# A change to a kernel

A Trainium2 kernel in Tile. Each change is traced through the code before it is run; then its result is given, and at the end why.

## The inputs

From the reference program:

~~~python
D_MODEL = 1024
BATCH = 1
SEQ = 1024
DEPTH = 1
GLA_HEADS = 4
GLA_DK = D_MODEL // 2 // GLA_HEADS
GLA_DV = D_MODEL // GLA_HEADS
GLA_RANK = 16
GLA_GATE_NORM = 16.0
GDN_HEADS = 8
GDN_DK = D_MODEL // GDN_HEADS
GDN_DV = D_MODEL // GDN_HEADS
CONV_K = 4
CHUNK = 64
D_FF = 4 * D_MODEL
EPS = 1e-6
GLA_QK = GLA_HEADS * GLA_DK
GLA_V = GLA_HEADS * GLA_DV
GDN_QK = GDN_HEADS * GDN_DK
GDN_V = GDN_HEADS * GDN_DV
GDN_CONV_DIM = 2 * GDN_QK + GDN_V
IN_WIDTHS = (GLA_QK, GLA_QK, GLA_V, GLA_V, GLA_RANK,
             GDN_CONV_DIM, GDN_V, GDN_HEADS, GDN_HEADS,
             D_MODEL, D_MODEL)
IN_DIM = 2 * GLA_QK + 2 * GLA_V + GLA_RANK + GDN_CONV_DIM + GDN_V + 2 * GDN_HEADS + 2 * D_MODEL
kernel_name = 'hybrid_gla_gdn_gated_merge_block'
_drawn_inputs = setup_inputs
def setup_inputs(seed: int = 0) -> dict:
    key = jax.random.key(seed)
    ks = jax.random.split(key, 24)
    L, D = DEPTH, D_MODEL
    f32 = jnp.float32
    def nrm(k, shape, scale):
        return jax.random.normal(k, shape, f32) * scale
    def gain(k, n):
        return 1.0 + 0.02 * jax.random.normal(k, (L, n), f32)
    dt = jnp.exp(jax.random.uniform(ks[13], (L, GDN_HEADS), f32, np.log(1e-3), np.log(1e-1)))
    return {
        'x': jax.random.normal(ks[0], (BATCH, SEQ, D), f32),
        'c': jax.random.normal(ks[1], (BATCH, D), f32),
        'ada_w': nrm(ks[2], (L, D, 6 * D), D ** -0.5),
        'ada_b': nrm(ks[3], (L, 6 * D), 0.02),
        'pre_mix_w': gain(ks[4], D),
        'post_mix_w': gain(ks[5], D),
        'pre_mlp_w': gain(ks[6], D),
        'post_mlp_w': gain(ks[7], D),
        'w_in': nrm(ks[8], (L, D, IN_DIM), D ** -0.5),
        'gla_w_lr': nrm(ks[9], (L, GLA_RANK, GLA_QK), GLA_RANK ** -0.5),
        'gla_b_lr': nrm(ks[10], (L, GLA_QK), 0.1),
        'gla_onorm_w': gain(ks[11], GLA_DV),
        'gdn_conv_w': nrm(ks[12], (L, CONV_K, GDN_CONV_DIM), CONV_K ** -0.5),
        'gdn_a_log': jnp.log(jax.random.uniform(ks[14], (L, GDN_HEADS), f32, 1.0, 16.0)),
        'gdn_dt_bias': dt + jnp.log(-jnp.expm1(-dt)),
        'gdn_onorm_w': gain(ks[15], GDN_DV),
        'w_branch_gla': nrm(ks[16], (L, GLA_V, D), GLA_V ** -0.5),
        'w_branch_gdn': nrm(ks[17], (L, GDN_V, D), GDN_V ** -0.5),
        'w_out': nrm(ks[18], (L, D, D), D ** -0.5),
        'mlp_w1': nrm(ks[19], (L, D, D_FF), D ** -0.5),
        'mlp_w2': nrm(ks[20], (L, D_FF, D), D_FF ** -0.5),
    }
def setup_inputs(seed=0):
    import zlib
    import numpy as np
    out = dict(_drawn_inputs(seed))
    spreads = {}
    factors = {'pre_mix_w': 3.241,
     'post_mix_w': 4.996,
     'pre_mlp_w': 19.06,
     'post_mlp_w': 24.034,
     'gla_onorm_w': 31.208,
     'gdn_onorm_w': 32.409,
     'gla_b_lr': 3.012}
    for name, (base, spread) in spreads.items():
        noise = np.random.default_rng([zlib.crc32(name.encode()), seed]).standard_normal(out[name].shape)
        drawn = base * np.exp(spread * noise) if base else spread * noise
        out[name] = __import__('jax').numpy.asarray(drawn.astype(out[name].dtype))
    for name, factor in factors.items():
        out[name] = (out[name] * factor).astype(out[name].dtype)
    return out
~~~

## The kernel

This version passes the check below. Parts that the changes do not touch are left out, as marked.

~~~python
from contextlib import ExitStack, nullcontext
import concourse.bass as bass
import concourse.tile as tile
from concourse import mybir
from concourse.masks import make_identity
from concourse._compat import with_exitstack
F32 = mybir.dt.float32
F32R = mybir.dt.float32r
I32 = mybir.dt.int32
U32 = mybir.dt.uint32
AF = mybir.ActivationFunctionType
ALU = mybir.AluOpType
PSUM = bass.MemoryType.PSUM
DRAM = bass.MemoryType.DRAM
D = 1024
S = 1024
NT = 8
EPS = 1e-6
C_AQ, C_AK, C_AV, C_AG, C_LR = 0, 512, 1024, 2048, 3072
C_DQ, C_DK, C_DV, C_DG, C_BETA, C_DA, C_MA, C_MD = 3088, 4112, 5136, 6160, 7184, 7192, 7200, 8224
N4, NWT, NHD, NSL = 30, 8, 4, 2
class InOrder:
    def __init__(self, tc, engine):
        self.tc, self.engine, self.strict, self.last = tc, engine, False, None
    def __getattr__(self, name):
        fn = getattr(self.engine, name)
        if not self.strict:
            return fn
        def call(*args, **kw):
            with self.tc.issue_after(self.last) if self.last else nullcontext():
                r = fn(*args, **kw)
            self.last = r.ins
            return r
        return call
@with_exitstack
def block_kernel(ctx: ExitStack, tc: tile.TileContext, x, c, ada_w, ada_b, pre_mix_w, post_mix_w,
# ... lines 37 to 41 left out
    w_out, mlp_w1, mlp_w2, out = w_out[0], mlp_w1[0], mlp_w2[0], out[0]
    cp = ctx.enter_context(tc.tile_pool(name="cp", bufs=1))
    sm = ctx.enter_context(tc.tile_pool(name="sm", bufs=3))
    w4 = ctx.enter_context(tc.tile_pool(name="w4", bufs=1))
    rp = ctx.enter_context(tc.tile_pool(name="rp", bufs=2))
    pm = ctx.enter_context(tc.tile_pool(name="pm", bufs=2, space=PSUM))
    pa = ctx.enter_context(tc.tile_pool(name="pa", bufs=4, space=PSUM))
    dr = ctx.enter_context(tc.tile_pool(name="dr", bufs=1, space=DRAM))
    V, A, G, T = engines = [InOrder(tc, e) for e in (nc.vector, nc.scalar, nc.gpsimd, nc.tensor)]
    DMA, ST = nc.sync, nc.scalar
    uid, last = [0], {}
    def nm(p):
        uid[0] += 1
        return f"{p}{uid[0]}"
    tag_bufs = {"w4": N4, "wt": NWT, "hd": NHD, "sl": NSL}
    def t4(shape=(128, 1024), dt=F32, p="t", tag="w4"):
        return w4.tile(list(shape), dt, tag=tag, name=nm(p), bufs=tag_bufs[tag])
    def pmt():
        return pm.tile([128, 1024], F32, tag="pm", name=nm("pm"))
    def pat(shape=(128, 512)):
        return pa.tile(list(shape), F32, tag="pa", name=nm("pa"))
    def dump(name, src, dst=None):
        if dbg and name in dbg:
            DMA.dma_start(dbg[name] if dst is None else dst(dbg[name]), src)
    def rsqrt(v, n):
        if n == 64:
            r, t = t4((128, n), p="rs"), t4((128, n), p="rt")
        else:
            r, t = small(n, "rs"), small(n, "rt")
        V.tensor_scalar(t.bitcast(I32), v.bitcast(I32), 1, None, ALU.logical_shift_right)
        V.tensor_scalar(r.bitcast(I32), t.bitcast(I32), -1.0, float(0x5F3759DF), ALU.mult, ALU.add)
        V.tensor_scalar(v, v, -0.5, None, ALU.mult)
        for _ in range(3):
            if n == 1:
                V.scalar_tensor_tensor(t, r, r, v, ALU.mult, ALU.mult)
            else:
                V.tensor_mul(t, r, r)
                V.tensor_mul(t, t, v)
            last["rs"] = V.scalar_tensor_tensor(r, t, 1.5, r, ALU.add, ALU.mult).ins
        return r
    def small(n, p="s", bufs=3, dt=F32):
        return sm.tile([128, n], dt, tag=f"{p}{n}", name=nm(p), bufs=bufs)
# ... lines 84 to 90 left out
        A.activation(t, ps, AF.Tanh, scale=0.5)
        for h_ in (slice(0, 512), slice(512, 1024)):
# ... lines 93 to 95 left out
        A.activation(dst, src, AF.Tanh, scale=0.5)
# ... lines 97 to 105 left out
    for src, n in ((c, 8), (ada_b, 48), (pre_mix_w, 8), (pre_mlp_w, 8), (post_mix_w, 8), (post_mlp_w, 8), (gla_b_lr, 4),
                   (gla_onorm_w, 2), (gdn_onorm_w, 1)):
# ... lines 108 to 116 left out
        for dst, src in smalls[2 * i:2 * i + 2]:
            with tc.issue_after(last["ld"]):
                last["ld"] = DMA.dma_start(dst, src).ins
    ident = cp.tile([128, 128], F32, name="ident")
# ... lines 121 to 126 left out
    raw_lba = rp.tile([128, 8, 32], F32, tag="raw", name=nm("raw"))
# ... lines 128 to 131 left out
    sh2 = cp.tile([128, 8], F32, name="sh2")
    am2 = cp.tile([128, 8], F32, name="am2")
    bm1 = cp.tile([128, 8], F32, name="bm1")
    def load_w(w, c0, n=256):
        raw = rp.tile([128, 8, n], F32, tag="raw", name=nm("raw"))
# ... lines 137 to 139 left out
        e.strict = True
# ... lines 141 to 152 left out
    ps = pat()
# ... lines 154 to 168 left out
        for kp in range(4):
# ... lines 170 to 209 left out
    banks = [pat() for _ in range(4)]
    for _ in range(2):
        ps = pmt()
# ... lines 213 to 220 left out
        banks = [pat() for _ in range(4)]
# ... lines 222 to 260 left out
        def get(k, hf, lo):
            t = L[k] if lo else H[k]
            return t[:, hf * 512:(hf + 1) * 512]
# ... lines 264 to 267 left out
    def at(dt, fn):
        agenda.append((clock[0] + dt, len(agenda) + uid[0] * 100000, fn))
        agenda.sort(key=lambda e: e[:2])
        uid[0] += 1
# ... lines 272 to 276 left out
    def tick():
        clock[0] += 1
        run_due()
    def flush():
        while agenda:
            tick()
    def conv_w_tile(raw_ap, shape, tag="wt", E=G):
        wH = t4(shape, F32R, "wH", tag)
        wL = t4(shape, F32R, "wL", tag)
        A.copy(wH, raw_ap)
        E.tensor_tensor(wL, raw_ap, wH.bitcast(F32), ALU.subtract)
        return wH, wL
    def load_raw(w, c0, n=256):
        return raws0.pop(c0, None) or load_w(w, c0, n)
    def mm3(ps_ap, wh, wl, xh, xl, first, end):
        T.matmul(ps_ap, wh, xh, start=first, stop=False)
        T.matmul(ps_ap, wh, xl, start=False, stop=False)
        last["pe"] = T.matmul(ps_ap, wl, xh, start=False, stop=end).ins
    def dense_k(ps, wH, wL, rhs, k):
        for (wt, lo) in ((wH, 0), (wH, 1), (wL, 0)):
# ... lines 297 to 308 left out
        for w, c0, n, kt, E in plan:
# ... lines 310 to 321 left out
    def dense_b(rhs):
        wH, wL = next_w()
        ps = pmt()
# ... lines 325 to 329 left out
        for _ in range(n):
            yield dense_b(rhs)
    def first_tiles():
# ... lines 333 to 335 left out
        raw = load_raw(w_in, C_DK)
        wH, wL = [t4((128, 8, 128), F32R, "w0", "wt") for _ in range(2)]
        A.copy(wH, raw)
        pl, pk = pmt(), pmt()
        def mm(k, lo, parts="lk"):
            for part in parts:
                for hf in range(2):
                    hs_ = slice(hf * 512, (hf + 1) * 512)
                    st, sp, r_ = k == 0 and lo == 0, k == 7 and lo == 1, h_rhs(k, hf, lo)
# ... lines 345 to 352 left out
        for _ in range(WARM):
# ... lines 354 to 376 left out
        for part in "lk":
# ... lines 378 to 381 left out
        sb = t4((64, 1024), p="lba")
# ... lines 383 to 416 left out
        bt, at = sb64("bt"), sb64("at")
# ... lines 418 to 431 left out
        A.activation(e, e, AF.Exp, scale=-1.0)
# ... lines 433 to 453 left out
        ps = pat()
        for i, src in enumerate((beta, gc, kse)):
# ... lines 456 to 471 left out
        A.activation(y, ps, AF.Copy, scale=ccol[:, 3 * 24 + ct:3 * 24 + ct + 1])
# ... lines 473 to 485 left out
    def blocks(dst, src, rows=range(0, 128, 32)):
# ... lines 487 to 489 left out
    def token_sums(sq, dst, dt, add=0.0):
        z = {}
        def part(hf):
            if not hf:
                z["t"], z["r"] = t4(p="sqt"), small(32, "sqr", 2)
            h_ = slice(hf * 512, (hf + 1) * 512)
            V.transpose(z["t"][:, h_], sq[:, h_])
            V.reduce_sum(z["r"][:, hf * 16:(hf + 1) * 16], r3(z["t"][:, h_], 16), axis=mybir.AxisListType.X)
# ... lines 498 to 506 left out
    def gdn_k(h, ps, dt):
        k = silu_half(conv(ps, 8 + h))
        ktok = t4(p="ktok")
        def tr(hf):
            pt = pat()
            for i in range(4):
                T.transpose(pt[:, i * 128:(i + 1) * 128], k[:, (hf * 4 + i) * 128:(hf * 4 + i + 1) * 128], ident)
            for i in range(4):
                j = hf * 4 + i
                A.activation(ktok[:, j * 128:(j + 1) * 128], pt[:, i * 128:(i + 1) * 128], AF.Square,
                             accum_out=ssK[:, h * 8 + j:h * 8 + j + 1])
            A.copy(ktok[:, hf * 512:(hf + 1) * 512], pt)
            if hf:
                ST.dma_start(kt_d[h], ktok)
# ... lines 521 to 536 left out
    def gdn_A(h, kT, dt):
        dt_ = Dk.pop(h)
        a0 = t4(p="a0")
        def gram(hf):
            pt = pat()
# ... lines 542 to 562 left out
        ps = pat()
# ... lines 564 to 567 left out
    def solve():
# ... lines 569 to 583 left out
        for j in range(1, 63):
            n = 63 - j
            row = X[j // RB][:, j % RB, j + 1:]
            ops, off = [], 0
# ... lines 588 to 607 left out
    def gdn_head(h):
# ... lines 609 to 624 left out
        def u2():
# ... lines 626 to 644 left out
        def att(hf):
            pt = pat()
            for i in range(4):
                sl = slice((hf * 4 + i) * 128, (hf * 4 + i + 1) * 128)
# ... lines 649 to 668 left out
        def wt_(hf):
            pt = pat()
# ... lines 671 to 676 left out
        def vt_(hf):
            pt = pat()
# ... lines 679 to 690 left out
        def c1(t):
            sl = slice(t * 128, (t + 1) * 128)
# ... lines 693 to 696 left out
            v2 = c["vn"] = sm.tile([128, 256], F32, tag="gst", name=nm("vn"), bufs=3)
# ... lines 698 to 700 left out
        def c2(t):
            sl = slice(t * 128, (t + 1) * 128)
# ... lines 703 to 717 left out
            if i == 3:
                for i in range(4):
                    t_ = hf * 4 + i
                    A.activation(ob[:, t_ * 128:(t_ + 1) * 128], po[:, i * 128:(i + 1) * 128], AF.Square,
                                 accum_out=so[:, t_:t_ + 1])
# ... lines 723 to 763 left out
    def gla_head(hh):
# ... lines 765 to 780 left out
        def scores(hf):
            pt = pat()
# ... lines 783 to 792 left out
            a_ = slice(hf * 4, hf * 4 + 4)
# ... lines 794 to 802 left out
        def ktr(hf):
            pt = pat()
# ... lines 805 to 816 left out
        for g in range(2):
            ps = pmt()
            vtile, vlow = t4((128, 4, 256), F32R, p="v"), t4((128, 4, 256), F32R, p="v", tag="hd")
            for i in range(4):
                tok = slice((g * 4 + i) * 128, (g * 4 + i + 1) * 128)
                pp = ps[:, i * 256:(i + 1) * 256]
                for k in range(8):
                    wh, wl = wv[k // 4]
# ... lines 825 to 836 left out
        def state(t):
            st, sl = c["st"], slice(t * 128, (t + 1) * 128)
# ... lines 839 to 847 left out
            V.tensor_tensor(sts[:, t % 2, 1], sn, sts[:, t % 2, 0].bitcast(F32), ALU.subtract)
        def step(t):
            sl = slice(t * 128, (t + 1) * 128)
            vh, vl = [v_[:, t % 4, :] for v_ in vts[t // 4]]
            e = t % 2
            if e == 0:
                c["po"] = pat()
            po = c["po"]
            mm3(po[:, e * 256:(e + 1) * 256], atH[:, t, :], atL[:, t, :], vh, vl, True, t == 0)
            if t:
                sp = sts[:, (t - 1) % 2]
                mm3(po[:, e * 256:(e + 1) * 256], qH[:, sl], qL[:, sl], sp[:, 0], sp[:, 1], False, True)
            if t < NT - 2:
                state(t + 1)
            if e:
                for t_ in (t - 1, t):
                    A.activation(ob[t // 4][:, t_ % 4, :], po[:, (t_ % 2) * 256:(t_ % 2 + 1) * 256], AF.Square,
                                 accum_out=so[:, t_:t_ + 1])
                A.copy(ob[t // 4][:, t % 4 - 1:t % 4 + 1, :], po.rearrange("p (t q) -> p t q", t=2))
            if t == NT - 1:
                V.tensor_scalar(so, so, 1.0 / 256, EPS, ALU.mult, ALU.add)
                r = rsqrt(so, 8)
                for g in range(2):
                    G.tensor_tensor(ob[g], ob[g], colb(r[:, g * 4:g * 4 + 4], 4, 256), ALU.mult)
        at(2, lambda: state(0))
        for t in range(NT):
            at(3 + t, lambda t=t: step(t))
        sg = []
        for psg in dense_n(2, h_rhs):
            sg.append(silu_twice(psg))
            if len(sg) == 1 and hh < 3:
                gla_gate(hh + 1)
        def fin(ft, g, half):
            if not half:
                c["pt"] = t4((128, 512), p="obT")
            pt = c["pt"]
            blocks(r3(pt, 4), ob[g][:, :, ft * 128:(ft + 1) * 128], ((0, 32), (64, 96))[half])
            if not half:
                return
            s_ = sg[ft][:, g * 512:(g + 1) * 512]
            V.scalar_tensor_tensor(s_, pt, gon[:, ft:ft + 1], s_, ALU.mult, ALU.mult)
            if g:
                at(2, lambda: ST.dma_start(oa_d[hh * 2 + ft], sg[ft]))
                dump("oaT", sg[ft], lambda t: t[(hh * 2 + ft) * 128:(hh * 2 + ft + 1) * 128, :])
        for i, dt in enumerate((1, 3, 10, 12, 18, 20, 25, 27) if hh < 3 else (0, 2, 11, 13, 19, 20, 27, 29)):
            at(dt, lambda i=i: fin(i // 4, i // 2 % 2, i % 2))
    sig_d = [[dr.tile([128, 1024], F32, name=f"sg_d{i}_{j}") for j in range(8)] for i in range(2)]
    def branch_gate(i):
        for j, ps in enumerate(dense_n(8, h_rhs)):
            s_ = t4(p="sig")
            sigmoid(s_, ps, A)
            at(4, lambda s_=s_, j=j: ST.dma_start(sig_d[i][j], s_))
            yield
    gw_d = [dr.tile([1024], F32, name=f"gw_d{i}") for i in range(2)]
    ADA = ((2048, 16, 72, None), (3072, 24, None, sh2), (4096, 32, None, am2), (5120, 40, 80, None))
    adat = {}
    def ada_rest(n):
        i, k = divmod(n, 8)
        raw = t4(p="araw", tag="sl")
        DMA.dma_start(raw, ada_w[k * 128:(k + 1) * 128, ADA[i][0]:ADA[i][0] + 1024])
        at(8, lambda: ada_sum(i, k, raw))
    def ada_sum(i, k, raw):
        if k == 0:
            adat[i] = t4(p="aacc", tag="hd")
            V.tensor_scalar(adat[i], raw, sc[:, k:k + 1], None, ALU.mult)
        else:
            V.scalar_tensor_tensor(adat[i], raw, sc[:, k:k + 1], adat[i], ALU.mult, ALU.add)
        if k == 7:
            at(3, lambda: ada_total(i))
    def ada_total(i):
        _, b0, w0, dst = ADA[i]
        acc, ps, bias = adat.pop(i), pat(), adab[:, b0:b0 + 8]
        for j in range(8):
            T.matmul(ps[:, j:j + 1], acc[:, j * 128:(j + 1) * 128], ones[:, 0:1], start=True, stop=True)
        if dst is None:
            g = small(8, "gcol", 1)
            V.tensor_tensor(g, ps[:, 0:8], bias, ALU.add)
            V.tensor_tensor(g, g, vcol[:, w0:w0 + 8], ALU.mult)
            at(2, lambda: ada_row(i, g))
        else:
            V.tensor_tensor(dst, ps[:, 0:8], bias, ALU.add)
            if dst is am2:
                V.scalar_tensor_tensor(am2, am2, 1.0, premlp, ALU.add, ALU.mult)
    def ada_row(i, g):
        ps, row = pat(), sm.tile([128, 256], F32, tag="gst", name=nm("grow"), bufs=3)[:, 0:128]
        T.transpose(ps[0:8, 0:128], g, ident)
        V.tensor_copy(row[0:8], ps[0:8, 0:128])
        ST.dma_start(gw_d[i // 3].rearrange("(r p) -> r p", p=128), row[0:8])
# ... lines 936 to 938 left out
    with tc.issue_after(G.last):
        causal = t4((128, 128), p="causal")
        G.memset(causal, 1.0)
        G.affine_select(out=causal, in_=causal, compare_op=ALU.is_ge, fill=0.0, base=0,
                        pattern=[[1, 128]], channel_multiplier=-1)
        G.tensor_copy(cmask, causal)
        G.memset(negmask, 0.0)
        G.affine_select(out=negmask, in_=negmask, compare_op=ALU.is_ge, fill=-1e30, base=0,
                        pattern=[[1, 128]], channel_multiplier=-1)
    gs = gates_small(sb_lba)
    def key_tiles():
        with tc.issue_after(G.last), tc.issue_after(A.last):
            ahead[1] = next(ahead[0])
        yield pk0
        yield from dense_n(7, h_rhs)
    for h, ps in enumerate(key_tiles()):
# ... lines 955 to 957 left out
        elif h == 1:
# ... lines 959 to 964 left out
    at(26, lambda: next(sv))
    due = 34.0
    for j in range(64):
        at(int(due), lambda: next(sv, None))
        due += (0.3 + j * (63 - j) * 2.2e-3) * 0.9
    smask[0] = t4(p="smask")
    G.memset(smask[0], 1.0)
    G.memset(smask[0].rearrange("p (t q) -> p t q", q=64)[:, :, 0:1], 0.0)
    for i in range(2):
        for j, _ in enumerate(branch_gate(i)):
            if (i, j) == (1, 6):
                gla_gate(0)
    gatt.append(t4((128, 8, 128), p="gatt"))
    G.memset(gatt[0], 0.0)
    for n in range(32):
        at(2 + 13 * n, lambda n=n: ada_rest(n))
    for hh in range(4):
        gla_head(hh)
    class Split:
        def __init__(self, srcs, tags):
            self.srcs, self.tags, self.F, self.H, self.L = srcs, tags, {}, [], []
        def load(self, k):
            f = self.F[k] = t4(p="os", tag=self.tags[k % len(self.tags)])
            DMA.dma_start(f, self.srcs[k])
        def split(self, k):
            f = self.F.pop(k)
            self.H.append(t4(dt=F32R, p="oH"))
            self.L.append(t4(dt=F32R, p="oL"))
            A.copy(self.H[k], f)
            V.tensor_tensor(self.L[k], f, self.H[k].bitcast(F32), ALU.subtract)
        def plan(self, ticks, ahead):
            for k, dt in enumerate(ticks):
                at(max(dt - ahead, 0), lambda k=k: self.load(k))
                at(dt, lambda k=k: self.split(k))
        def rhs(self):
            while len(self.H) < 8:
                tick_free()
            return rhs_full(self.H, self.L)
    def tick_free():
        clock[0] = max(clock[0], agenda[0][0])
        run_due()
    for i in range(2):
        u_ = t4((128, 8, 128), p="U")
        G.memset(u_, 0.0)
        Ub.append(u_)
    oa_s, od_s = Split(oa_d, ("sl", "sl", "hd", "wt")), Split(od_d, ("hd",))
    for h in range(8):
        gdn_head(h)
    def load_sig(i, j):
        s_ = t4(p="sl", tag="sl")
        DMA.dma_start(s_, sig_d[i][j])
        return s_
    za = []
    for j, ps in enumerate(dense_n(8, oa_s.rhs())):
        if j == 5:
            od_s.plan((6, 8, 10, 12, 13, 14, 15, 16), 4)
        s_ = load_sig(0, j)
        z_ = t4(p="za")
        last["ev"] = V.tensor_mul(z_, ps, s_).ins
        za.append(z_)
    mH = [[None] * 2 for _ in range(4)]
    mL = [[None] * 2 for _ in range(4)]
    for j, ps in enumerate(dense_n(8, od_s.rhs())):
        s_ = load_sig(1, j)
        V.tensor_mul(s_, ps, s_)
        V.tensor_add(za[j], za[j], s_)
        dump("mT", za[j], lambda t: t[j * 128:(j + 1) * 128, :])
        for kp, hf in {1: ((0, 0), (0, 1)), 3: ((1, 0), (1, 1)), 5: ((2, 0),), 7: ((3, 0), (2, 1), (3, 1))}.get(j, ()):
            H = mH[kp][hf] = t4((128, 2, 512), F32R, "mH")
            L = mL[kp][hf] = t4((128, 2, 512), F32R, "mL")
            for i in range(2):
                z_ = za[2 * kp + i][:, hf * 512:(hf + 1) * 512]
                V.tensor_copy(H[:, i, :], z_)
                V.tensor_tensor(L[:, i, :], z_, H[:, i, :].bitcast(F32), ALU.subtract)
    wo = []
    for k2 in range(4):
        raw = rp.tile([128, 2, 1024], F32, tag="raw", name=nm("raw"))
        DMA.dma_start(raw, w_out[k2 * 256:(k2 + 1) * 256, :].rearrange("(k p) c -> p k c", p=128))
        for i in range(2):
            wo.append(conv_w_tile(raw[:, i, :], (128, 1024), "wt" if k2 < 2 else "w4", G if k2 < 2 else V))
# ... lines 1045 to 1056 stand in the diff
                for cf in range(2):
# ... lines 1058 to 1209 stand in the diff
_OUTS = [((1, 1024, 1024), 'float32')]
def kernel(**inputs):
    import numpy as _np
    import concourse.bacc as _bacc
    import concourse.tile as _tile
    from concourse import mybir as _mybir
    from concourse.bass_utils import run_bass_kernel_spmd as _run
    nc = _bacc.Bacc("TRN2", target_bir_lowering=False, num_devices=1)
    arrays, args = {}, []
    for name in _INS:
        a = _np.ascontiguousarray(inputs[name])
        arrays[f"in_{name}_dram"] = a
        args.append(nc.dram_tensor(f"in_{name}_dram", a.shape, _mybir.dt.from_np(a.dtype), kind="ExternalInput").ap())
    for i, (shape, dtype) in enumerate(_OUTS):
        dt = _mybir.dt.from_np(_np.dtype(dtype))
        args.append(nc.dram_tensor(f"out_{i}_dram", shape, dt, kind="ExternalOutput").ap())
    with _tile.TileContext(nc) as tc:
        block_kernel(tc, *args)
    r = _run(nc, [arrays], core_ids=[0])
    return r.results[0]["out_0_dram"]
~~~

## The check

Each version is built for the chip and then run in the instruction-level simulator with its race detector on. The run must end, and the outputs must be finite and agree with the reference within bounds. A version can fail by a data race, a semaphore race, a deadlock, NaN or inf, wrong values, a read of memory that it has not written, or a refusal by the build. The simulator fills memory that was never written with NaN and refuses most reads of bytes that still belong to an earlier tile. Tile gives a tile its slot at its first write; tiles of one tag take their slots in the order in which the code first writes them, while other ready work may be reordered; a deadlock over slots is found when the kernel is built. The race detector takes semaphore waits and drains, with what follows from them, as order. Queue order serves between TensorE's matmuls and transposes, except in the row-tile case below; on another engine it does not order a compute instruction's write after an earlier compute instruction's read, whatever the distance. It also counts as data races, when nothing orders them, two engines on one PSUM bank and 32-partition quadrant, reads included; two matmuls from different row tiles of one tiling mode into one bank and quadrant; and two Pool instructions in which different Q7 cores both read or both write the same 16 partitions, the cores being counted from each operand's start partition. A wait on an engine's compute instruction covers its earlier compute instructions. Most reads of SBUF or PSUM bytes last written under another tensor's name are refused, padding included.

## Change 1, to the kernel above

~~~diff
--- before.py
+++ after.py
@@ -1045,12 +1045,113 @@
     gw1 = t4(p="gw1", tag="hd")
     DMA.dma_start(gw1, gw_d[0].partition_broadcast(128))
     x1_d = [dr.tile([128, 1024], F32, name=f"x1_d{i}") for i in range(8)]
-    gH = [[None] * 2 for _ in range(4)]
-    gL = [[None] * 2 for _ in range(4)]
-    h2s = []
+    flush()
+    LD = InOrder(tc, nc.sync)
+    for e in (*engines, LD):
+        e.strict = True
+    sub, add, mul = ALU.subtract, ALU.add, ALU.mult
+    HALF = (slice(0, 512), slice(512, 1024))
+    FULL = slice(0, 1024)
+    def tt(E, o, a, b, op):
+        return E.tensor_tensor(o, a, b, op)
+    def pair_tile(p, tag="w4", dt=F32):
+        return t4((128, 2, 512), dt, p, tag)
+    F = [[None] * 4 for _ in range(2)]
+    ops = {}
+    def split_op(key, src, kps=(0, 1), tag="w4"):
+        for kp in kps:
+            H, L = ops[key, kp] = [pair_tile("o" + key, tag, F32R) for _ in range(2)]
+            A.copy(H, src[kp])
+            tt(V, L, src[kp], H.bitcast(F32), sub)
+    def token_chain(t, ps, xr):
+        hf, to = t // 4, slice(t % 4 * 128, t % 4 * 128 + 128)
+        z, xh = t4(p="z", tag="hd"), t4(p="xh", tag="hd")
+        v, v2 = small(1, "cv"), small(1, "cv")
+        s = {}
+        def norm1():
+            V.tensor_scalar(v, v, 1.0 / D, EPS, ALU.mult, ALU.add)
+            r = rsqrt(v, 1)
+            V.scalar_tensor_tensor(xr, z, r, xr, ALU.mult, ALU.add)
+            dump("x1", xr, lambda y: y[t * 128:(t + 1) * 128, :])
+        def norm2():
+            V.tensor_scalar(v2, v2, 1.0 / D, EPS, ALU.mult, ALU.add)
+            r = rsqrt(v2, 1)
+            V.tensor_scalar(xh, xr, r, None, ALU.mult)
+        def tr(g):
+            pt = pat()
+            for i in range(4):
+                T.transpose(pt[:, i * 128:(i + 1) * 128], xh[:, (g * 4 + i) * 128:(g * 4 + i + 1) * 128], ident)
+            for i in range(4):
+                k = g * 4 + i
+                if F[hf][k // 2] is None:
+                    F[hf][k // 2] = pair_tile("F")
+                A.activation(F[hf][k // 2][:, k % 2, to], pt[:, i * 128:(i + 1) * 128], AF.Identity,
+                             scale=am2[:, k:k + 1], bias=sh2[:, k:k + 1])
+        A.activation(xh, ps, AF.Square, accum_out=v)
+        tt(V, z, ps, gw1, mul)
+        at(1, norm1)
+        at(3, lambda: A.activation(z, xr, AF.Square, accum_out=v2))
+        at(4, norm2)
+        at(6, lambda: LD.dma_start(x1_d[t], xr))
+        at(8, lambda: tr(0))
+        at(9, lambda: tr(1))
+    def load_x(t):
+        xr = t4(p="xr", tag="sl")
+        LD.dma_start(xr, x[t * 128:(t + 1) * 128, :])
+        return xr
+    NG = 16
+    NC_ = 8
+    y_d = [dr.tile([7, 128, 2, 512], F32, name=f"y_d{c}") for c in range(NC_)]
+    u_d = [dr.tile([128, 512], F32, name=f"u_d{g}") for g in range(NG)]
+    def mmc(ps, w, m, start, stop, cont):
+        last["pe"] = T.matmul(ps, w, m, start=start, stop=stop, skip_group_check=cont).ins
+    def prod1(ps, w, key, first):
+        for k in range(4):
+            H, L = ops[key, k // 2]
+            wh, wl, xh, xl = w[:, 0, k], w[:, 1, k], H[:, k % 2], L[:, k % 2]
+            mmc(ps, wh, xh, first and k == 0, False, not first)
+            mmc(ps, wh, xl, False, False, not first)
+            mmc(ps, wl, xh, False, k == 3, not first)
+            if k % 2:
+                tick()
+    def w_high(src):
+        w = t4((128, 2, 4, 128), F32R, "w1", "wt")
+        A.copy(w[:, 0], src)
+        return w
+    def w_low(w, src):
+        tt(V, w[:, 1], src, w[:, 0].bitcast(F32), sub)
+    raw1 = {}
+    def load_pass1(g):
+        r_ = rp.tile([128, 8, 2, 128], F32, tag="raw", name=nm("raw"))
+        for i in range(2):
+            LD.dma_start(r_[:, :, i, :], mlp_w1[:, (g + i) * 256:(g + i) * 256 + 128].rearrange("(k p) c -> p k c", p=128))
+            raw1[g + i] = r_[:, :, i, :]
+    w1 = {}
+    def prep_pass1(g, k, dt):
+        src = raw1[g][:, 4 * k:4 * k + 4, :]
+        def high():
+            w1[g, k] = w_high(src)
+        at(dt, high)
+        at(dt + 1, lambda: w_low(w1[g, k], src))
+    xrs = {0: load_x(0)}
     for t in range(NT):
         hf, to = t // 4, (t % 4) * 128
         ps = pmt()
+        if t + 1 < NT:
+            xrs[t + 1] = load_x(t + 1)
+        if t == 4:
+            load_pass1(0)
+        if t == 5:
+            at(6, lambda: split_op("B11", F[0][0:2], (0,)))
+            at(7, lambda: split_op("B11", F[0][0:2], (1,)))
+            load_pass1(2)
+        if t == 6:
+            at(6, lambda: split_op("B21", F[0][2:4], (0,)))
+        if t == 7:
+            prep_pass1(0, 0, 3)
+            prep_pass1(0, 1, 4)
+            at(6, lambda: split_op("B21", F[0][2:4], (1,)))
+            prep_pass1(1, 0, 6)
         for k in range(8):
             H, L = mH[k // 2][hf][:, k % 2, to:to + 128], mL[k // 2][hf][:, k % 2, to:to + 128]
             for (lh, w_) in ((H, 0), (H, 1), (L, 0)):
@@ -1058,152 +1159,344 @@
                     last["pe"] = T.matmul(ps[:, cf * 512:(cf + 1) * 512], lh, wo[k][w_][:, cf * 512:(cf + 1) * 512],
                                           start=(k == 0 and w_ == 0 and lh is H), stop=(k == 7 and lh is L)).ins
             tick()
-        xr = t4(p="xr", tag="sl")
-        DMA.dma_start(xr, x[t * 128:(t + 1) * 128, :])
-        jk = t4(p="jk")
-        v = small(1, "cv")
-        A.activation(jk, ps, AF.Square, accum_out=v)
-        V.tensor_scalar(v, v, 1.0 / D, EPS, ALU.mult, ALU.add)
-        r = rsqrt(v, 1)
-        V.scalar_tensor_tensor(jk, ps, r, gw1, ALU.mult, ALU.mult)
-        V.tensor_add(xr, xr, jk)
-        at(5, lambda xr=xr, t=t: ST.dma_start(x1_d[t], xr))
-        dump("x1", xr, lambda z: z[t * 128:(t + 1) * 128, :])
-        v = small(1, "cv")
-        A.activation(jk, xr, AF.Square, accum_out=v)
-        V.tensor_scalar(v, v, 1.0 / D, EPS, ALU.mult, ALU.add)
-        r = rsqrt(v, 1)
-        V.tensor_scalar(jk, xr, r, None, ALU.mult)
-        h2 = t4((128, 8, 128), p="h2")
-        h2s.append(h2)
-        def tr(g, jk=jk, h2=h2):
-            pt = pat()
-            for i in range(4):
-                T.transpose(pt[:, i * 128:(i + 1) * 128], jk[:, (g * 4 + i) * 128:(g * 4 + i + 1) * 128], ident)
-            for i in range(4):
-                k = g * 4 + i
-                A.activation(h2[:, k, :], pt[:, i * 128:(i + 1) * 128], AF.Identity, scale=am2[:, k:k + 1], bias=sh2[:, k:k + 1])
-        def split(hf=hf):
-            for kp in range(4):
-                H = gH[kp][hf] = t4((128, 2, 512), F32R, "gH")
-                L = gL[kp][hf] = t4((128, 2, 512), F32R, "gL")
-                for i in range(4):
-                    src = h2s[hf * 4 + i][:, 2 * kp:2 * kp + 2, :]
-                    h_, l_ = H[:, :, i * 128:(i + 1) * 128], L[:, :, i * 128:(i + 1) * 128]
-                    V.tensor_copy(h_, src)
-                    V.tensor_tensor(l_, src, h_.bitcast(F32), ALU.subtract)
-        at(9, lambda tr=tr: tr(0))
-        at(10, lambda tr=tr: tr(1))
-        if t % 4 == 3:
-            at(11, split)
-    NG = 16
-    w1t, yt = {}, {}
-    def load_w1(g):
-        raw = load_raw(mlp_w1, g * 256)
-        w1t[g] = [conv_w_tile(raw[:, :, i * 128:(i + 1) * 128], (128, 8, 128)) for i in range(2)]
-    def mlp1(g, hf):
-        ps = pmt()
+        token_chain(t, ps, xrs.pop(t))
+    def t_ops():
+        b11, b21, b12, b22 = [F[hf][2 * kh:2 * kh + 2] for hf in range(2) for kh in range(2)]
+        def cast(key, src, kp, tag="w4"):
+            ops[key, kp] = [pair_tile("o" + key, tag, F32R) for _ in range(2)]
+            A.copy(ops[key, kp][0], src[kp])
+        def low(key, src, kp):
+            H, L = ops[key, kp]
+            tt(V, L, src[kp], H.bitcast(F32), sub)
+        def steps(key, o, a, b, tag="w4"):
+            if a:
+                yield lambda: tt(V, o[0], a[0], b[0], sub)
+                yield lambda: (tt(V, o[1], a[1], b[1], sub), cast(key, o, 0, tag))
+            else:
+                yield lambda: cast(key, o, 0, tag)
+            yield lambda: (low(key, o, 0), cast(key, o, 1, tag))
+            yield lambda: low(key, o, 1)
+        for s_ in (("B22", b22, None, None, "hd"), ("T1", b12, b12, b11), ("T2", b12, b22, b12), ("T3", b11, b12, b11),
+                   ("T4", b21, b21, b12)):
+            yield from steps(*s_)
+    todo = []
+    def some(n):
+        for _ in range(min(n, len(todo))):
+            todo.pop(0)()
+    raw2 = {}
+    def load_pass2(g):
+        r_ = raw2[g] = rp.tile([128, 8, 256], F32, tag="raw", name=nm("raw"))
+        LD.dma_start(r_, mlp_w1[:, g * 256:(g + 1) * 256].rearrange("(k p) c -> p k c", p=128))
+    w2p = {}
+    def prep_pass2(g):
+        raw = raw2[g]
+        q = {(i, k): raw[:, 4 * k:4 * k + 4, i * 128:(i + 1) * 128] for i in range(2) for k in range(2)}
+        def high(key, src):
+            w2p[g, key] = w_high(src)
+        def low(key, src):
+            w_low(w2p[g, key], src)
+        return [lambda: tt(V, q[1, 0], q[1, 0], q[1, 1], add),
+                lambda: (tt(V, q[0, 0], q[1, 0], q[0, 0], sub), high("P5", q[1, 0])),
+                lambda: (high("P6", q[0, 0]), low("P5", q[1, 0])),
+                lambda: (low("P6", q[0, 0]), tt(V, q[1, 0], q[1, 1], q[0, 0], sub)),
+                lambda: (high("P7", q[1, 0]), tt(V, q[0, 1], q[0, 1], q[0, 0], sub), high("P4", q[1, 1])),
+                lambda: (low("P7", q[1, 0]), high("P3", q[0, 1])),
+                lambda: low("P4", q[1, 1]),
+                lambda: low("P3", q[0, 1])]
+    uys = {}
+    def load_uy(g):
+        uy = uys[g] = pair_tile("uy")
+        LD.dma_start(uy[:, 0], u_d[g])
+        LD.dma_start(uy[:, 1], y_d[g // 2][0, :, g % 2, :])
+    at(12, lambda: todo.extend(t_ops()))
+    for g in range(NG):
+        ps = pat()
+        uy = pair_tile("uy", "sl")
+        if g % 2 == 0:
+            at(3, lambda g=g: load_pass1(g + 4) if g + 4 < NG else load_pass2((g + 4 - NG) // 2))
+        if g + 1 < NG:
+            if g:
+                prep_pass1(g + 1, 0, 0)
+            prep_pass1(g + 1, 1, 1)
+        if g == NG - 2:
+            todo += prep_pass2(0)
+        if g == NG - 1:
+            load_uy(0)
+        for j in (1, 3) if g < NG - 2 else range(4):
+            at(j, lambda: some(1))
+        prod1(ps, w1.pop((g, 0)), "B11", True)
+        A.copy(uy[:, 0], ps)
+        prod1(ps, w1.pop((g, 1)), "B21", False)
+        A.activation(uy[:, 1], ps, AF.Relu)
+        A.activation(uy[:, 1], uy[:, 1], AF.Square)
+        def store(g=g, uy=uy):
+            LD.dma_start(u_d[g], uy[:, 0])
+            LD.dma_start(y_d[g // 2][0, :, g % 2, :], uy[:, 1])
+        at(2, store)
+    BANK = {"P6": "b", "P5": "c", "P3": "c", "P7": "d", "P4": "d"}
+    OPS1 = {"P6": "T2", "P7": "T3", "P5": "T1", "P4": "T4", "P3": "B22"}
+    state = {}
+    def banks_of(g):
+        s_ = state[g] = {}
+        p = [pat() for _ in range(3)] if g % 2 else [pmt()]
+        if g % 2:
+            s_["b"], s_["c"], s_["d"] = p
+        else:
+            q_ = pmt()
+            s_["b"], s_["c"], s_["d"] = p[0][:, HALF[0]], p[0][:, HALF[1]], q_[:, HALF[0]]
+        s_["y2"], s_["yx"] = pair_tile("y2"), pair_tile("yx")
+        s_["uy"] = uys.pop(g)
+    def relu2(t):
+        A.activation(t, t, AF.Relu)
+        A.activation(t, t, AF.Square)
+    def done(g, key):
+        s_ = state[g]
+        u2, y11 = s_["uy"][:, 0], s_["uy"][:, 1]
+        y21, y22, y12 = s_["y2"][:, 0], s_["y2"][:, 1], s_["yx"][:, 0]
+        if key == "P6":
+            tt(V, u2, s_["b"], u2, add)
+        elif key == "P7":
+            tt(V, y22, s_["d"], u2, add)
+        elif key == "P5":
+            tt(V, y22, s_["c"], y22, add)
+            relu2(y22)
+        elif key == "P4":
+            tt(V, y21, s_["d"], u2, add)
+            relu2(y21)
+        else:
+            tt(V, y12, s_["c"], u2, add)
+            relu2(y12)
+    def sums_y(g):
+        s_ = state[g]
+        c, e = g // 2, g % 2
+        y11 = s_["uy"][:, 1]
+        y21, y22, y12 = s_["y2"][:, 0], s_["y2"][:, 1], s_["yx"][:, 0]
+        def put(s0, src):
+            LD.dma_start(y_d[c][s0:s0 + src.shape[1], :, e, :].rearrange("s p q -> p s q"), src)
+        if c == NC_ - 1:
+            return [lambda: put(1, s_["y2"]), lambda: put(3, s_["yx"][:, 0:1])]
+        sa, sb = pair_tile("sa"), pair_tile("sb")
+        return [lambda: tt(V, sa[:, 0], y12, y22, add),
+                lambda: (tt(V, sa[:, 1], sa[:, 0], y11, sub), tt(G, sb[:, 0], y11, y12, sub)),
+                lambda: (put(1, s_["y2"]), tt(G, sb[:, 1], y21, sa[:, 1], sub)),
+                lambda: put(3, sa),
+                lambda: None,
+                lambda: put(5, sb)]
+    def product1(g, key):
+        s_ = state[g]
+        prod1(s_[BANK[key]], w2p.pop((g, key)), OPS1[key], key not in ("P3", "P4"))
+        at(0, lambda: done(g, key))
+    GROUPS = ((0,), (1, 2), (3, 4), (5, 6))
+    ORD = ("P1", "P2", "P5", "P3", "P6", "P7", "P4")
+    SLOT = {"P1": 0, "P2": 1, "P4": 2, "P5": 3, "P6": 4, "P7": 5, "P3": 6}
+    seq = [(gi, key, c) for gi, grp in enumerate(GROUPS) for key in ORD for c in grp]
+    yo, wop, wb = {}, {}, {}
+    def load_w2(c, top):
+        if top:
+            r_ = rp.tile([128, 2, 1024], F32, tag="raw", name=nm("raw"))
+            LD.dma_start(r_, mlp_w2[c * 512:(c + 1) * 512, :].rearrange("(g a p) d -> a p g d", g=2, a=2)[0])
+            wb[c, "11"], wb[c, "12"] = r_[:, :, HALF[0]], r_[:, :, HALF[1]]
+        else:
+            for j, h_ in enumerate(HALF):
+                b_ = wb[c, f"2{j + 1}"] = pair_tile("wb")
+                LD.dma_start(b_, mlp_w2[c * 512:(c + 1) * 512, h_].rearrange("(g a p) d -> a p g d", g=2, a=2)[1])
+    def load_y(n):
+        _, key, c = seq[n]
+        H, L = yo[n] = pair_tile("yH", "w4", F32R), pair_tile("yL", "w4", F32R)
+        LD.dma_start(L.bitcast(F32), y_d[c][SLOT[key]])
+    def high_y(n):
+        H, L = yo[n]
+        A.copy(H, L.bitcast(F32))
+    def low_y(n):
+        H, L = yo[n]
+        tt(V, L, L.bitcast(F32), H.bitcast(F32), sub)
+    WSRC = {"P1": "11", "P2": "21", "P5": "12", "P3": "22", "P6": "12", "P7": "11", "P4": "21"}
+    def sum_w(n):
+        _, key, c = seq[n]
+        o, a, b = {"P5": ("12", "12", "11"), "P6": ("12", "22", "12"), "P7": ("11", "12", "11"),
+                   "P4": ("21", "21", "12")}.get(key, (None,) * 3)
+        if o:
+            tt(V, wb[c, o], wb[c, a], wb[c, b], sub)
+    def high_w(n):
+        _, key, c = seq[n]
+        H, L = wop[n] = pair_tile("w2", "wt", F32R), pair_tile("w2", "wt", F32R)
+        A.copy(H, wb[c, WSRC[key]])
+    def low_w(n):
+        _, key, c = seq[n]
+        H, L = wop[n]
+        tt(V, L, wb[c, WSRC[key]], H.bitcast(F32), sub)
+    def stage(n, offs, fn):
+        if n + offs < len(seq):
+            fn(n + offs)
+    def part(ps, y, w, i, first, end, cont):
+        (yH, yL), (wH, wL) = y, w
+        to = slice(i * 128, (i + 1) * 128)
         for f in range(2):
-            wH, wL = w1t[g][f]
-            pp = ps[:, f * 512:(f + 1) * 512]
-            for k in range(8):
-                mm3(pp, wH[:, k, :], wL[:, k, :], gH[k // 2][hf][:, k % 2, :], gL[k // 2][hf][:, k % 2, :], k == 0, k == 7)
-                if k % 2:
-                    tick()
-        r = t4(p="r", tag="hd")
-        A.activation(r, ps, AF.Relu)
-        A.activation(r, r, AF.Square)
-        H, L = t4((128, 2, 512), F32R, "yH"), t4((128, 2, 512), F32R, "yL")
-        r_ = r.rearrange("p (t q) -> p t q", t=2)
-        V.tensor_copy(H, r_)
-        G.tensor_tensor(L, r_, H.bitcast(F32), ALU.subtract)
-        yt[(g, hf)] = (H, L)
-    def load_w2(g):
-        raw = rp.tile([128, 2, 1024], F32, tag="raw", name=nm("raw"))
-        DMA.dma_start(raw, mlp_w2[g * 256:(g + 1) * 256, :].rearrange("(k p) c -> p k c", p=128))
-        return [conv_w_tile(raw[:, i, :], (128, 1024)) for i in range(2)]
-    yacc, post = [None] * NT, []
+            mmc(ps, yH[:, f, to], wH[:, f], first and f == 0, False, cont)
+            mmc(ps, yH[:, f, to], wL[:, f], False, False, cont)
+            mmc(ps, yL[:, f, to], wH[:, f], False, end and f == 1, cont)
+        tick()
+    LOADY = 4
+    def start2():
+        at(0, lambda: (load_w2(0, True), load_y(0)))
+        at(2, lambda: (load_w2(0, False), load_y(1)))
+        at(3, lambda: high_y(0))
+        at(4, lambda: (load_y(2), low_y(0), high_w(0)))
+        at(5, lambda: (low_w(0), high_y(1)))
+        at(6, lambda: (load_y(3), low_y(1), high_w(1)))
+        at(7, lambda: (low_w(1), sum_w(2)))
+    some(len(todo))
+    banks_of(0)
+    ahead2 = prep_pass2(1)
+    for j in range(4):
+        at(j, ahead2.pop(0))
+    product1(0, "P6")
+    for g in range(NG):
+        if g + 1 < NG:
+            load_uy(g + 1)
+            if g + 2 < NG:
+                at(4, lambda g=g: load_pass2(g + 2))
+            for j in range(4):
+                at((2, 3, 4, 5)[j] if g == 0 else j, ahead2.pop(0))
+            if g + 2 < NG:
+                at(5, lambda g=g: ahead2.extend(prep_pass2(g + 2)))
+                for j in range(4):
+                    at((6, 7, 8, 9)[j], lambda: ahead2.pop(0)())
+        else:
+            start2()
+        product1(g, "P7")
+        product1(g, "P5")
+        if g + 1 < NG:
+            banks_of(g + 1)
+            product1(g + 1, "P6")
+        product1(g, "P4")
+        product1(g, "P3")
+        for j, fn in enumerate(sums_y(g)):
+            at(3 + j, fn)
     gw2 = [None]
-    def mlp2(g, w2, toks):
-        for t in toks:
-            hf, to = t // 4, (t % 4) * 128
-            halves = t == NT - 1 and g[-1] == NG - 1
-            ps = [pat(), pat()] if halves else pmt()
-            for cfs in ((0,), (1,)) if halves else ((0, 1),):
-                for g_ in g:
-                    H, L = yt[(g_, hf)]
-                    for f in range(2):
-                        hh_, ll_ = H[:, f, to:to + 128], L[:, f, to:to + 128]
-                        for (lh, w_) in ((hh_, 0), (hh_, 1), (ll_, 0)):
-                            for cf in cfs:
-                                T.matmul(ps[cf] if halves else ps[:, cf * 512:(cf + 1) * 512], lh,
-                                         w2[g_][f][w_][:, cf * 512:(cf + 1) * 512],
-                                         start=(g_ == g[0] and f == 0 and w_ == 0 and lh is hh_),
-                                         stop=(g_ == g[-1] and f == 1 and lh is ll_))
-            if g[0] == 0:
-                yacc[t] = t4(p="ya")
-                V.tensor_copy(yacc[t], ps)
-            elif g[-1] < NG - 1:
-                V.tensor_tensor(yacc[t], ps, yacc[t], ALU.add)
+    big = [pmt(), pmt()]
+    yacc = [t4(p="ya") for _ in range(NT)]
+    pend = {}
+    def read(gi, key, i, ps):
+        a_, h_ = {"P2": (i, 0), "P5": (4 + i, 1), "P3": (i, 1), "P6": (i, 1), "P7": (4 + i, 1), "P4": (4 + i, 0)}[key]
+        dst = yacc[a_][:, HALF[h_]]
+        if gi == 0 and key in ("P2", "P5", "P3", "P4"):
+            A.copy(dst, ps)
+        else:
+            tt(V, dst, ps, dst, add)
+    def read1(i):
+        a_ = big[i // 2][:, HALF[i % 2]].unsqueeze(1).to_broadcast([128, 2, 512])
+        for t in (i, 4 + i):
+            d_ = yacc[t].rearrange("p (a b) -> p a b", a=2)
+            tt(V, d_, a_, d_, add)
+    banks = {}
+    def last_ops():
+        c = NC_ - 1
+        def yb(s0):
+            H, L = yo["e", s0] = pair_tile("yH", "w4", F32R), pair_tile("yL", "w4", F32R)
+            LD.dma_start(L.bitcast(F32), y_d[c][s0])
+        def yh(s0):
+            high_y(("e", s0))
+        def yl(s0):
+            low_y(("e", s0))
+        def wh(key, tag):
+            H, L = wop["e", key] = pair_tile("w2", tag, F32R), pair_tile("w2", tag, F32R)
+            A.copy(H, wb[c, key])
+        def wl(key):
+            H, L = wop["e", key]
+            tt(V, L, wb[c, key], H.bitcast(F32), sub)
+        def gate():
+            gw2[0] = t4(p="gw2", tag="sl")
+            LD.dma_start(gw2[0], gw_d[1].partition_broadcast(128))
+        return [(-3, 0, lambda: (load_w2(c, True), yb(0))), (-3, 2, lambda: (load_w2(c, False), yb(1))),
+                (-2, 0, lambda: (yb(3), yb(2), gate())),
+                (-2, 1, lambda: wh("11", "hd")), (-2, 2, lambda: (wl("11"), yh(0))), (-2, 3, lambda: (yl(0), wh("12", "hd"))),
+                (-1, 0, lambda: (wl("12"), yh(1))), (-1, 1, lambda: (yl(1), wh("21", "wt"))),
+                (-1, 2, lambda: (wl("21"), wh("22", "wt"))), (-1, 3, lambda: (wl("22"), yh(3))),
+                (-1, 4, lambda: (yl(3), yh(2))), (-1, 5, lambda: yl(2))]
+    due = {}
+    for gi, grp in enumerate(GROUPS[1:]):
+        n = seq.index((gi + 1, "P1", grp[0]))
+        for j, c in enumerate(grp):
+            due.setdefault(n - 4 + j, []).append((0, lambda c=c: load_w2(c, True)))
+            due.setdefault(n - 3 + j, []).append((0, lambda c=c: load_w2(c, False)))
+    for n, dt, fn in last_ops():
+        due.setdefault(len(seq) + n, []).append((dt, fn))
+    for n in range(len(seq)):
+        gi, key, c = seq[n]
+        grp = GROUPS[gi]
+        first, end = c == grp[0], c == grp[-1]
+        for dt, fn in due.get(n, ()):
+            at(dt, fn)
+        at(0, lambda n=n: stage(n, LOADY, load_y))
+        at(0, lambda n=n: stage(n, 2, high_y))
+        at(1, lambda n=n: stage(n, 2, low_y))
+        at(1, lambda n=n: stage(n, 2, high_w))
+        at(2, lambda n=n: stage(n, 2, low_w))
+        at(3, lambda n=n: stage(n, 3, sum_w))
+        for i in range(4):
+            if key == "P1":
+                ps = big[i // 2][:, HALF[i % 2]]
+                start, cont = gi == 0 and first, gi > 0
             else:
-                finish(t, ps)
+                if first and key in ("P2", "P5", "P6"):
+                    banks[i] = pat()
+                ps = banks[i]
+                start, cont = first and key in ("P2", "P5", "P6"), key not in ("P2", "P5", "P6")
+            part(ps, yo[n], wop[n], i, start, end, cont)
+            if end and key != "P1":
+                at(1, lambda gi=gi, key=key, i=i, ps=ps: read(gi, key, i, ps))
+            if end and key == "P1" and gi == len(GROUPS) - 1:
+                at(6 + 3 * i, lambda i=i: read1(i))
+        yo.pop(n)
+        wop.pop(n)
+    post = []
     def finish(t, ps):
         ya, xr, jk, yg, end = yacc[t], t4(p="xr"), t4(p="jk"), t4(p="yg"), t == NT - 1
-        DMA.dma_start(xr, x1_d[t])
-        parts = [slice(0, 512), slice(512, 1024)] if end else [slice(0, 1024)]
+        LD.dma_start(xr, x1_d[t])
+        parts = HALF if end else [FULL]
         v2 = small(2, "fv")
         for i, c_ in enumerate(parts):
-            add = V.tensor_tensor(ya[:, c_], ps[i] if end else ps, ya[:, c_], ALU.add).ins
-            sq = A.activation(jk[:, c_], ya[:, c_], AF.Square, accum_out=v2[:, i:i + 1]).ins
+            tt(V, ya[:, c_], ps[i] if end else ps, ya[:, c_], add)
+            A.activation(jk[:, c_], ya[:, c_], AF.Square, accum_out=v2[:, i:i + 1])
         for i, c_ in enumerate(parts):
-            ins = (V if end and not i else G).tensor_tensor(yg[:, c_], ya[:, c_], gw2[0][:, c_], ALU.mult).ins
+            tt(V if end and not i else G, yg[:, c_], ya[:, c_], gw2[0][:, c_], mul)
         while post:
-            post.pop()(add, sq, ins)
+            post.pop()()
         v = small(1, "cv")
         if end:
             V.tensor_add(v, v2[:, 0:1], v2[:, 1:2])
         V.tensor_scalar(v, v if end else v2[:, 0:1], 1.0 / D, EPS, ALU.mult, ALU.add)
         r = rsqrt(v, 1)
-        def scale(add, sq, ins):
+        def scale():
             if t == NT - 2:
-                with tc.issue_after(add):
-                    V.scalar_tensor_tensor(xr, yg, r, xr, ALU.mult, ALU.add)
+                V.scalar_tensor_tensor(xr, yg, r, xr, ALU.mult, ALU.add)
             else:
-                with tc.issue_after(sq):
-                    A.activation(yg, yg, AF.Copy, scale=r)
-                with tc.issue_after(ins):
-                    G.tensor_tensor(xr, xr, yg, ALU.add)
-            DMA.dma_start(out[t * 128:(t + 1) * 128, :], xr)
+                A.activation(yg, yg, AF.Copy, scale=r)
+                tt(G, xr, xr, yg, add)
+            LD.dma_start(out[t * 128:(t + 1) * 128, :], xr)
         if not end:
             post.append(scale)
         else:
             for i, c_ in enumerate(parts):
                 V.scalar_tensor_tensor(xr[:, c_], yg[:, c_], r, xr[:, c_], ALU.mult, ALU.add)
-                (ST if i else DMA).dma_start(out[t * 128:(t + 1) * 128, c_], xr[:, c_])
-    load_w1(0)
-    load_w1(1)
-    mlp1(0, 0)
-    mlp1(1, 0)
-    mlp1(0, 1)
-    mlp1(1, 1)
-    w2 = {0: load_w2(0)}
-    mlp2((0,), w2, range(NT))
-    for g in range(2, NG):
-        load_w1(g)
-        fold = g == NG - 1
-        if not fold:
-            w2[g - 1] = load_w2(g - 1)
-        mlp1(g, 0)
-        if not fold:
-            mlp2((g - 1,), w2, range(0, 4))
-        mlp1(g, 1)
-        if not fold:
-            mlp2((g - 1,), w2, range(4, 8))
-    gw2[0] = t4(p="gw2", tag="hd")
-    DMA.dma_start(gw2[0], gw_d[1].partition_broadcast(128))
-    for g in (NG - 2, NG - 1):
-        w2[g] = load_w2(g)
-    mlp2((NG - 2, NG - 1), w2, range(NT))
+                (ST if i else LD).dma_start(out[t * 128:(t + 1) * 128, c_], xr[:, c_])
+    YS = {(0, 0): 0, (0, 1): 1, (1, 0): 3, (1, 1): 2}
+    flush()
+    for t in range(NT):
+        hf, to = t // 4, slice(t % 4 * 128, t % 4 * 128 + 128)
+        end = t == NT - 1
+        ps = [pat(), pat()] if end else pmt()
+        for cfs in ((0,), (1,)) if end else ((0, 1),):
+            for a_ in range(2):
+                H, L = yo["e", YS[hf, a_]]
+                for f in range(2):
+                    for (lh, w_) in ((H, 0), (H, 1), (L, 0)):
+                        for cf in cfs:
+                            w = wop["e", f"{a_ + 1}{cf + 1}"][w_]
+                            T.matmul(ps[cf] if end else ps[:, HALF[cf]], lh[:, f, to], w[:, f],
+                                     start=(a_ == 0 and f == 0 and w_ == 0 and lh is H), stop=(a_ == 1 and f == 1 and lh is L))
+        finish(t, ps)
 _INS = ['x', 'c', 'ada_w', 'ada_b', 'pre_mix_w', 'post_mix_w', 'pre_mlp_w', 'post_mlp_w', 'w_in', 'gla_w_lr',
         'gla_b_lr', 'gla_onorm_w', 'gdn_conv_w', 'gdn_a_log', 'gdn_dt_bias', 'gdn_onorm_w', 'w_branch_gla',
         'w_branch_gdn', 'w_out', 'mlp_w1', 'mlp_w2']
~~~

### Trace

1. The diff, hunk by hunk.
 - Hunk 1, head: `flush()`, then a new wrapper `LD = InOrder(tc, nc.sync)`, and `strict = True` on V, A, G, T and LD.
 - Hunk 1, helpers: `token_chain` (tag "hd" for `z`, `xh`; w4 for F), `load_x` (tag "sl"), DRAM tiles `y_d` and `u_d`, `prod1`, and pass-1 weight loads (tag "raw", operands in "wt").
 - Hunk 1, loop head: `xrs = {0: load_x(0)}`, then `load_x(t + 1)` at the start of each trip, plus scheduled `split_op` and `prep_pass1`.
 - Hunk 2, first layer: the old chain gives way to `token_chain(t, ps, xrs.pop(t))`; pass 1 computes y11 (uy in "sl"), and pass 2 computes the other five products in pm and pa banks.
 - Hunk 2, second layer: a seven-product form over `GROUPS`, with P1 in `big` (pm) and the others in four pa banks; chunk 7 is done directly, with `finish` reading `yacc`.

2. Is the algebra of the first layer right? The comprehension yields b11, b21, b12, b22 for (hf, kh) = (0,0), (0,1), (1,0), (1,1). T1: b12 = B12-B11. T2: b12 = B22-T1. T3: b11 = T2-B11 = B22-B12. T4: b21 = B21-T2, a negated T4. The weights give S1 = A21+A22, S2 = S1-A11, then q[1,0] = A22-S2 = A11-A21, and q[0,1] = A12-S2. In `done`, y22 = P1+P6+P7+P5, y21 adds the bank holding P7 plus negated P4, and y12 adds P5+P3. These are the correct blocks.

3. Is the second layer right? A = Y^T gives A12 = y21 and A21 = y12. `sa` holds y12+y22 and that minus y11; `sb` holds y11-y12 and y21 minus S2. SLOT puts P5, P6, P7, P3 at 3, 4, 5, 6, matching `put(3, sa)` and `put(5, sb)`. The readers send P2 to C11, P5 and P6+P7 to C22, P5+P3 and P6 to C12, P6+P7+P4 to C21; `read1` adds P1 to all four. In group 0 each of the four quarters is first reached by one of the copies P2, P5, P3, P4. For chunk 7 slot 3 holds y12, as `YS` (1,0): 3 wants. The algebra closes.

4. Do the continued accumulations keep their bits? P3 and P4 run with start=False on the banks that P5 and P7 wrote, and no other start falls in those banks: each of b, c, d is a whole 512-float bank. The Trainium skill's PSUM page states that a matmul without `first_mm` adds where the bit is set and that engine reads do not change bits. This holds.

5. Tag "hd" in the token loop has 4 slots. gw1 holds one, and `z`, `xh` of t take two. At the end of trip t+1 the writes come in the order xh(t+1), z(t+1). z(t) was last read in `at(3, ... A.activation(z, xr, AF.Square, ...))`, already emitted by then, so z(t+1) has a slot. xh(t) is last read by `tr(1)` at 9, one tick into trip t+2, before xh(t+2). No overrun.

6. Tag "sl" in the token loop has NSL = 2 slots, and the diff does not change that constant. Which slot does each `xr` take, and when is the old one free? By hand, with the clock 0 at the start of trip 0:
 - Before the loop: `load_x(0)` writes xr0, slot 0.
 - Trip 0, clock 0: `load_x(1)` writes xr1, slot 1. Eight `tick()` calls bring the clock to 8. `token_chain(0, ...)` registers norm1 for 9, the square for 11, norm2 for 12 and `at(6, lambda: LD.dma_start(x1_d[t], xr))` for 14.
 - Trip 1, clock 8: `load_x(2)` is emitted now. It is the third tile of the tag. xr0 holds slot 0 and is still to be read at 9 to 14; xr1 holds slot 1 and its chain is not registered yet.
 So the first write of xr2 needs xr0 released, and xr0's release needs its last reader, the store emitted at clock 14.

7. Would that only be a stall? Slots pass on after all accessors of the earlier tile, and the store is an accessor traced later in the code. If the SP queue could be reordered, the store could be placed ahead of the load. The old code used plain `DMA` and `ST`, with no edge. Now both go through LD: `LD.dma_start(xr, x[t * 128:(t + 1) * 128, :])` and `LD.dma_start(x1_d[t], xr)`.
 LD was made strict by `for e in (*engines, LD): e.strict = True`, so `call` wraps each in `self.tc.issue_after(self.last)`. The order on LD is load xr0, load xr1, load xr2, store of xr0. The store therefore carries an edge behind the load of xr2.

8. The cycle: load of xr2 needs slot 0; slot 0 needs the release of xr0; the release needs the store of x1_d[0]; the store must issue after the load of xr2. Could another slot of the tag be free? There are only two, and the second holds xr1, whose readers (the chain from clock 16) and store at 22 come later still on the same LD chain. Could an earlier "sl" tile be the one that gives way? Those only need to be gone for xr0 and xr1 to enter; they add no slot. Nothing data-dependent enters, so the cycle exists on every schedule.

9. Does trip 0 or a later trip escape? Trip 0 does, since only two tiles exist. Every trip from 1 to 6 repeats the pattern: `load_x(t + 1)` precedes the store of t-1 by six ticks. Trip 1 already suffices.

10. Remaining places, briefly. In pass 1, uy in "sl" is first written two ticks into trip g, while the store of g-1 is emitted by `at(2, store)` at the second tick; two slots hold the pair. The pa rotation in layer two releases bank i through the `read` emitted one tick after its product, before the next `pat()` for i is written. `read1` takes one PSUM input with an SBUF input, which is legal on VectorE. No earlier Python-level fault shows in the printed lines; left-out lines cannot be judged.

11. Weighing: the arithmetic and the PSUM use look right, but the x prefetch on two "sl" slots with LD held in program order closes a cycle, certain and independent of values. It is met while the schedule is built, before any simulated value. The forecast is a slot deadlock between the load of xr2 and the store of x1_d[0].

Verdict before the run: it deadlocks (chance of passing: 6 in 100).

### Result

The version deadlocked.

~~~text
DeadlockException: Deadlock detected!
Tile xr2099_10582 (needed by I-10583, InstDMACopy from kernel.py::31) is waiting for a slot of tag 'sl' of pool 'w4' (bufs=2); all of that tag's slots are held by xr2085_10522, xr2087_10525.
If the tiles on a line above must be live at the same time, raise bufs= for their tag or give some of them another tag.
  line 1519, in kernel: with _tile.TileContext(nc) as tc:
~~~

## Trying a fix

Steps 6 to 8 found this: xr2099_10582 is the third x tile, loaded by I-10583 in trip 1, while xr2085_10522 and xr2087_10525 hold both slots of 'sl' (bufs=2). The eager prefetch needs to follow the store on LD that frees its slot.

~~~diff
--- before.py
+++ after.py
@@ -1139,5 +1139,5 @@
         ps = pmt()
         if t + 1 < NT:
-            xrs[t + 1] = load_x(t + 1)
+            at(7, lambda n=t + 1: xrs.update({n: load_x(n)}))
         if t == 4:
             load_pass1(0)
~~~

In trip t the store of t-1 falls at tick 6 and the load of t+1 now at tick 7, before xrs.pop needs it. LD then runs in slot order with two x tiles live. In pass 1, uy of g=1 follows the store of xr7 at clock 70. No space is added. The main risk is a hidden fault behind this one, such as the w4 count, which reaches 30 by the printed lines at clock 54. Chance of passing: 80 in 100.

The patched version passed the check.

The run confirms the new place of the load; the patched version was not run on a chip. The patch cures the fault: the load now follows the store that frees its slot. It gives up part of the prefetch lead, as the load moves from the head of the trip to its seventh tick. The w4 risk did not show. Tick order rests on the left-out body of `run_due`.

## Why change 1 failed

Two rules decide the case: a tag hands on a slot only after every traced accessor of the tile that holds it, and `issue_after(self.last)` keeps a strict queue in traced order. Before the change, `xr` was loaded at the end of its own trip on `DMA`, without such edges, and its store, due at `at(5, ...)`, was traced before the next load.

On a chip. The build stops while the instructions are being ordered, so no program exists and nothing reaches a chip.

The trace in hindsight. Steps 6 to 8 decided it. Step 5 is false in "z(t) was last read in `at(3, ... A.activation(z, xr, AF.Square, ...))`": there z is the output. Its last read is in `norm1`, due at 1; the access at 3 is a write. The slot count still holds: gw1, xh(t), xh(t+1) and z(t+1) make four. The clocks of step 6 assume that the left-out body of `run_due` fires items when due. The patched version supports the layer algebra, the continued accumulation and the other tag rotations in steps 2 to 5 and 10, since it differs only in the load's time.

To carry over. When a change prefetches into a tag and also forces program order on the DMA queue, check that with all slots held the emission of the oldest tile's last reader on that queue precedes the load that needs its slot.
